# A change to a kernel

A Trainium2 kernel in raw Bass. Each change is traced through the code before it is run; then its result is given, and at the end why.

## The reference

~~~python
import numpy as np
def setup_inputs():
    batch, seq, dim = 32, 512, 1024
    return {
        "x": np.random.randn(batch, seq, dim).astype(np.float32),
    }
def reference(x: np.ndarray) -> np.ndarray:
    relu_x = np.maximum(x, 0)
    return np.sum(relu_x, axis=-1).astype(np.float32)
import numpy as _np_drawn
_drawn = setup_inputs
def setup_inputs():
    _np_drawn.random.seed(29391719)
    return _drawn()
~~~

## The kernel

This version passes the check below.

~~~python
import concourse.bass as bass
from concourse import mybir
P = 128
D = 1024
BIG = 16
NB = 3
REGIONS = [1, 111, 16]
CHUNKS = [[(0, 0, 1), (1, 0, 15)]] + [[(1, 16 * c + 15, 16)] for c in range(6)]
ACT_STEPS = [[16], [7, 9], [7, 9], [7, 9], [4, 5, 7], [3, 4, 5]]
DVE_STEPS = [[16], [7, 4, 5], [7, 4, 5], [7, 4, 5], [4, 5, 7], [3, 4, 5]]
TAIL = [8, 4, 2]
CUT = 912
HEAD = 224
MID = 400
SHARE = 416
def kernel_body(
    nc: bass.Bass,
    x: bass.AP,
    out: bass.AP,
):
    fp32 = mybir.dt.float32
    ALU = mybir.AluOpType
    AF = mybir.ActivationFunctionType
    X = mybir.AxisListType.X
    B, S, _ = x.shape
    J = B * S // P
    NBIG = len(CHUNKS)
    assert BIG * NBIG + sum(TAIL) + 2 == J == sum(REGIONS)
    xr = x.rearrange("b s d -> (b s) d")
    of = out.rearrange("b s -> (b s)")
    start = [sum(REGIONS[:i]) for i in range(len(REGIONS))]
    xv = [
        xr[P * s : P * (s + n), :].rearrange("(p j) d -> p j d", p=P)
        for s, n in zip(start, REGIONS)
    ]
    ov = [of[P * s : P * (s + n)].rearrange("(p j) -> p j", p=P) for s, n in zip(start, REGIONS)]
    buf = nc.alloc_sbuf_tensor("buf", [P, NB, BIG, D], fp32)
    w = D - CUT
    seam = nc.alloc_sbuf_tensor("seam", [P, 2 + w + HEAD + 3], fp32)
    res = nc.alloc_sbuf_tensor("res", [P, J], fp32)
    turned = nc.alloc_sbuf_tensor("turned", [P, 32], fp32)
    aside = nc.alloc_psum_tensor("aside", [P, 4 * D], fp32)
    n_in = NBIG + len(TAIL) + 3
    s_in = [nc.alloc_semaphore(f"s_in{i}") for i in range(n_in)]
    s_act = nc.alloc_semaphore("s_act")
    s_dve = nc.alloc_semaphore("s_dve")
    s_fact = nc.alloc_semaphore("s_fact")
    s_fdve = nc.alloc_semaphore("s_fdve")
    s_half = nc.alloc_semaphore("s_half")
    s_seam = nc.alloc_semaphore("s_seam")
    s_last = nc.alloc_semaphore("s_last")
    s_turn = nc.alloc_semaphore("s_turn")
    s_store = nc.alloc_semaphore("s_store")
    s_out = nc.alloc_semaphore("s_out")
    sp, act, dve = nc.sync, nc.scalar, nc.vector
    NTWO = len(ACT_STEPS)
    done = [sum(map(len, DVE_STEPS[: c + 1])) for c in range(NTWO)]
    tb = NBIG % NB
    code = nc.main_func.blocks[0].instructions
    arrival = next(
        i
        for i, ins in enumerate(code)
        if ins.engine == mybir.EngineType.SP and type(ins).__name__ == "InstDrain"
    )
    for c in range(NBIG + 1):
        if c >= NB:
            sp.wait_ge(s_dve, done[c - NB])
        if c < NBIG:
            i = 0
            for g, j, n in CHUNKS[c]:
                sp.dma_start(
                    out=buf[:, c % NB, i : i + n, :], in_=xv[g][:, j : j + n, :]
                ).then_inc(s_in[c], 16)
                i += n
                if c == 0:
                    code.insert(arrival, code.pop())
                    arrival += 1
    r = 0
    tail = []
    for i, n in enumerate(TAIL):
        sp.dma_start(out=buf[:, tb, r : r + n, :], in_=xv[-1][:, r : r + n, :]).then_inc(
            s_in[NBIG + i], 16
        )
        tail.append((r, n, s_in[NBIG + i]))
        r += n
    rows = xv[-1].rearrange("p j d -> p (j d)")[:, r * D : (r + 2) * D]
    flat = buf[:, tb, r : r + 2, :].rearrange("p j d -> p (j d)")
    first, second, third = [(0, CUT), (D + MID, 2 * D), (D + HEAD, D + MID)]
    for k, (lo, hi) in enumerate((first, second, third)):
        sp.dma_start(out=flat[:, lo:hi], in_=rows[:, lo:hi]).then_inc(
            s_in[NBIG + len(TAIL) + k], 16
        )
    sp.dma_start(out=seam[:, 2 : 2 + w + HEAD], in_=rows[:, CUT : D + HEAD]).then_inc(s_seam, 16)
    sp.wait_ge(s_turn, 1)
    sp.dma_start(
        out=of[0:P].rearrange("(k q) -> k q", q=32), in_=turned[0:P:32, 0:32]
    ).then_inc(s_store, 16)
    sp.wait_ge(s_fact, 1)
    sp.wait_ge(s_fdve, 1)
    sp.wait_ge(s_in[-1], 16)
    sp.dma_start(out=ov[1][:, :], in_=res[:, start[1] : start[2]]).then_inc(s_store, 16)
    def on_act(t, acc, to=None):
        return act.activation(t if to is None else to, t, AF.Relu, accum_out=acc)
    def on_dve(t, acc, to=None):
        return dve.tensor_scalar(
            out=t if to is None else to,
            in0=t,
            scalar1=0.0,
            scalar2=None,
            op0=ALU.max,
            op1=ALU.add,
            accum_out=acc,
        )
    def row(c, i):
        return buf[:, c % NB, i, :], res[:, c * BIG + i : c * BIG + i + 1]
    k = 0
    for c in range(NTWO):
        alone = BIG - sum(ACT_STEPS[c])
        act.wait_ge(s_in[c], 16 * len(CHUNKS[c]))
        r = 0
        ready = []
        for n in ACT_STEPS[c]:
            t = buf[:, c % NB, r : r + n, :]
            act.activation(t, t, AF.Relu).then_inc(s_act, 1)
            k += 1
            ready += [k] * n
            r += n
        for i in range(BIG - alone // 2, BIG):
            on_act(*row(c, i))
        if alone:
            dve.wait_ge(s_in[c], 16 * len(CHUNKS[c]))
            for i in range(BIG - alone, BIG - alone // 2):
                on_dve(*row(c, i))
        r = seen = 0
        for n in DVE_STEPS[c]:
            if ready[r + n - 1] > seen:
                seen = ready[r + n - 1]
                dve.wait_ge(s_act, seen)
            dve.tensor_reduce(
                out=res[:, c * BIG + r : c * BIG + r + n],
                in_=buf[:, c % NB, r : r + n, :],
                axis=X,
                op=ALU.add,
            ).then_inc(s_dve, 1)
            r += n
        if c == 1:
            dve.wait_ge(s_dve, done[c])
            dve.transpose(out=turned[:, :], in_=res[:, 0:32]).then_inc(s_turn, 1)
    j0 = NBIG * BIG
    for c in range(NTWO, NBIG):
        act.wait_ge(s_in[c], 16 * len(CHUNKS[c]))
        dve.wait_ge(s_in[c], 16 * len(CHUNKS[c]))
        for i in range(BIG):
            ins = (on_act if i % 2 else on_dve)(*row(c, i))
            if i >= BIG - 2:
                ins.then_inc(s_fact if i % 2 else s_fdve, 1)
    aside_rows = [aside[:, i * D : (i + 1) * D] for i in range(1, 4)]
    for r, n, s in tail:
        act.wait_ge(s, 16)
        dve.wait_ge(s, 16)
        for i in range(r, r + n):
            t, acc = buf[:, tb, i, :], res[:, j0 + i : j0 + i + 1]
            if (i - r) % 2:
                on_act(t, acc, aside_rows.pop(0) if i >= sum(TAIL) - 5 else None)
            else:
                on_dve(t, acc)
    lo, hi = first
    act.wait_ge(s_in[-3], 16)
    dve.wait_ge(s_in[-3], 16)
    on_act(flat[:, lo : CUT // 2], seam[:, 0:1], aside[:, 0 : CUT // 2]).then_inc(s_half, 1)
    on_dve(flat[:, CUT // 2 : hi], seam[:, 1:2]).then_inc(s_half, 1)
    k = 2 + w
    lo, hi = second
    act.wait_ge(s_in[-2], 16)
    on_act(
        flat[:, lo : lo + SHARE], seam[:, k + HEAD : k + HEAD + 1], aside[:, 512 : 512 + SHARE]
    ).then_inc(s_seam, 1)
    dve.wait_ge(s_in[-2], 16)
    on_dve(flat[:, lo + SHARE : hi], seam[:, k + HEAD + 1 : k + HEAD + 2]).then_inc(s_seam, 1)
    lo, hi = third
    dve.wait_ge(s_in[-1], 16)
    on_dve(flat[:, lo:hi], seam[:, k + HEAD + 2 : k + HEAD + 3]).then_inc(s_seam, 1)
    act.wait_ge(s_seam, 16 + 3)
    act.wait_ge(s_half, 2)
    on_act(seam[:, 0:k], res[:, J - 2 : J - 1], aside[:, 1024 : 1024 + k]).then_inc(s_last, 1)
    dve.wait_ge(s_seam, 16 + 3)
    on_dve(seam[:, k : k + HEAD + 3], res[:, J - 1 : J]).then_inc(s_last, 1)
    sp.wait_ge(s_last, 2)
    sp.dma_start(out=ov[-1][:, :], in_=res[:, start[-1] : J]).then_inc(s_out, 16)
    sp.wait_ge(s_store, 16 * (len(REGIONS) - 1))
    sp.wait_ge(s_out, 16)
_INS = ['x']
_OUTS = [((32, 512), 'float32')]
def kernel(**inputs):
    import numpy as _np
    import concourse.bacc as _bacc
    from concourse import mybir as _mybir
    from concourse.bass_utils import run_bass_kernel_spmd as _run
    nc = _bacc.Bacc("TRN2", target_bir_lowering=False, num_devices=1)
    arrays, args = {}, []
    for name in _INS:
        a = _np.ascontiguousarray(inputs[name])
        if a.dtype.kind in "iu":
            a = a.astype(_np.int64)
        arrays[f"in_{name}_dram"] = a
        args.append(nc.dram_tensor(f"in_{name}_dram", a.shape, _mybir.dt.from_np(a.dtype), kind="ExternalInput").ap())
    for i, (shape, dtype) in enumerate(_OUTS):
        dt = _mybir.dt.from_np(_np.dtype(dtype))
        args.append(nc.dram_tensor(f"out_{i}_dram", shape, dt, kind="ExternalOutput").ap())
    kernel_body(nc, *args)
    r = _run(nc, [arrays], core_ids=[0])
    got = tuple(r.results[0][f"out_{i}_dram"] for i in range(len(_OUTS)))
    return got[0]
~~~

## The check

Each version is built for the chip and then run in the instruction-level simulator with its race detector on. The run must end, and the outputs must be finite and agree with the reference within bounds. A version can fail by a data race, a semaphore race, a deadlock, NaN or inf, wrong values, a read of memory that it has not written, or a refusal by the build. The simulator fills memory that was never written with NaN and refuses most reads of bytes that still belong to an earlier tile. The race detector takes semaphore waits and drains, with what follows from them, as order. Queue order serves between TensorE's matmuls and transposes, except in the row-tile case below; on another engine it does not order a compute instruction's write after an earlier compute instruction's read, whatever the distance. It also counts as data races, when nothing orders them, two engines on one PSUM bank and 32-partition quadrant, reads included; two matmuls from different row tiles of one tiling mode into one bank and quadrant; and two Pool instructions in which different Q7 cores both read or both write the same 16 partitions, the cores being counted from each operand's start partition. A wait on an engine's compute instruction covers its earlier compute instructions. Most reads of SBUF or PSUM bytes last written under another tensor's name are refused, padding included.

## Change 1, to the kernel above

~~~diff
--- before.py
+++ after.py
@@ -9,10 +9,10 @@
 ACT_STEPS = [[16], [7, 9], [7, 9], [7, 9], [4, 5, 7], [3, 4, 5]]
 DVE_STEPS = [[16], [7, 4, 5], [7, 4, 5], [7, 4, 5], [4, 5, 7], [3, 4, 5]]
 TAIL = [8, 4, 2]
-CUT = 912
-HEAD = 224
-MID = 400
-SHARE = 416
+CUT = 704
+HEAD = 72
+LAST = 160
+SHARE = 400
 def kernel_body(
     nc: bass.Bass,
     x: bass.AP,
@@ -36,7 +36,9 @@
     ov = [of[P * s : P * (s + n)].rearrange("(p j) -> p j", p=P) for s, n in zip(start, REGIONS)]
     buf = nc.alloc_sbuf_tensor("buf", [P, NB, BIG, D], fp32)
     w = D - CUT
-    seam = nc.alloc_sbuf_tensor("seam", [P, 2 + w + HEAD + 3], fp32)
+    q = 2 + w
+    e = q + HEAD
+    seam = nc.alloc_sbuf_tensor("seam", [P, e + LAST + 3], fp32)
     res = nc.alloc_sbuf_tensor("res", [P, J], fp32)
     turned = nc.alloc_sbuf_tensor("turned", [P, 32], fp32)
     aside = nc.alloc_psum_tensor("aside", [P, 4 * D], fp32)
@@ -85,12 +87,15 @@
         r += n
     rows = xv[-1].rearrange("p j d -> p (j d)")[:, r * D : (r + 2) * D]
     flat = buf[:, tb, r : r + 2, :].rearrange("p j d -> p (j d)")
-    first, second, third = [(0, CUT), (D + MID, 2 * D), (D + HEAD, D + MID)]
-    for k, (lo, hi) in enumerate((first, second, third)):
-        sp.dma_start(out=flat[:, lo:hi], in_=rows[:, lo:hi]).then_inc(
-            s_in[NBIG + len(TAIL) + k], 16
-        )
-    sp.dma_start(out=seam[:, 2 : 2 + w + HEAD], in_=rows[:, CUT : D + HEAD]).then_inc(s_seam, 16)
+    first, second = (0, CUT), (D + HEAD + LAST, 2 * D)
+    run, last = (CUT, D + HEAD), (D + HEAD, D + HEAD + LAST)
+    for (lo, hi), to, s in (
+        (first, flat[:, first[0] : first[1]], s_in[-3]),
+        (second, flat[:, second[0] : second[1]], s_in[-2]),
+        (run, seam[:, 2:e], s_in[-1]),
+        (last, seam[:, e : e + LAST], s_seam),
+    ):
+        sp.dma_start(out=to, in_=rows[:, lo:hi]).then_inc(s, 16)
     sp.wait_ge(s_turn, 1)
     sp.dma_start(
         out=of[0:P].rearrange("(k q) -> k q", q=32), in_=turned[0:P:32, 0:32]
@@ -169,22 +174,21 @@
     dve.wait_ge(s_in[-3], 16)
     on_act(flat[:, lo : CUT // 2], seam[:, 0:1], aside[:, 0 : CUT // 2]).then_inc(s_half, 1)
     on_dve(flat[:, CUT // 2 : hi], seam[:, 1:2]).then_inc(s_half, 1)
-    k = 2 + w
     lo, hi = second
+    p = e + LAST
     act.wait_ge(s_in[-2], 16)
-    on_act(
-        flat[:, lo : lo + SHARE], seam[:, k + HEAD : k + HEAD + 1], aside[:, 512 : 512 + SHARE]
-    ).then_inc(s_seam, 1)
+    on_act(flat[:, lo : lo + SHARE], seam[:, p : p + 1], aside[:, 512 : 512 + SHARE]).then_inc(
+        s_seam, 1
+    )
     dve.wait_ge(s_in[-2], 16)
-    on_dve(flat[:, lo + SHARE : hi], seam[:, k + HEAD + 1 : k + HEAD + 2]).then_inc(s_seam, 1)
-    lo, hi = third
+    on_dve(flat[:, lo + SHARE : hi], seam[:, p + 1 : p + 2]).then_inc(s_seam, 1)
     dve.wait_ge(s_in[-1], 16)
-    on_dve(flat[:, lo:hi], seam[:, k + HEAD + 2 : k + HEAD + 3]).then_inc(s_seam, 1)
-    act.wait_ge(s_seam, 16 + 3)
+    on_dve(seam[:, q:e], seam[:, p + 2 : p + 3]).then_inc(s_seam, 1)
     act.wait_ge(s_half, 2)
-    on_act(seam[:, 0:k], res[:, J - 2 : J - 1], aside[:, 1024 : 1024 + k]).then_inc(s_last, 1)
+    act.wait_ge(s_in[-1], 16)
+    on_act(seam[:, 0:q], res[:, J - 2 : J - 1], aside[:, 1024 : 1024 + q]).then_inc(s_last, 1)
     dve.wait_ge(s_seam, 16 + 3)
-    on_dve(seam[:, k : k + HEAD + 3], res[:, J - 1 : J]).then_inc(s_last, 1)
+    on_dve(seam[:, e : p + 3], res[:, J - 1 : J]).then_inc(s_last, 1)
     sp.wait_ge(s_last, 2)
     sp.dma_start(out=ov[-1][:, :], in_=res[:, start[-1] : J]).then_inc(s_out, 16)
     sp.wait_ge(s_store, 16 * (len(REGIONS) - 1))
~~~

### Trace

1. The diff, hunk by hunk.
 - Constants: CUT 704, HEAD 72, LAST 160 (new), SHARE 400; MID is gone.
 - `seam` is resized through new names `q` and `e`.
 - The last four input DMAs become `first`, `second`, `run`, `last`, on `s_in[-3]`, `s_in[-2]`, `s_in[-1]`, `s_seam`.
 - Engine tail: partial-sum columns move to `p`, `p+1`, `p+2`. The third VectorE op reads `seam[:, q:e]` instead of `flat`. ScalarE's last op loses `wait_ge(s_seam, 16 + 3)` and gains `wait_ge(s_in[-1], 16)`. The last VectorE op covers `seam[:, e : p + 3]`.

2. Numbers. w = 1024-704 = 320, q = 322, e = 394, p = 394+160 = 554, and `seam` has 557 columns. The highest index used is p+3 = 557, which is in bounds. The growth over 341 columns is 216 x 4 = 864 bytes. Per partition, `buf` takes 196608, `seam` 2228, `res` 512 and `turned` 128, or 199476 in total. The usable space is about 212992, so it fits.

3. Do the four DMAs cover both rows exactly once? `first` = (0, 704), `run` = (704, 1096), `last` = (1096, 1256), `second` = (1256, 2048). They abut and total 2048. Shapes: `run` has 392 columns into `seam[:, 2:394]`, also 392. `last` has 160 into `seam[:, 394:554]`. `first` and `second` go to equal slices of `flat`. The shapes match.

4. Is row J-2 = 126 summed right? ScalarE reduces flat 0:352 to `seam[0]`, and VectorE reduces 352:704 to `seam[1]`. `seam[2:322]` holds columns 704:1024, 320 of them. `on_act(seam[:, 0:q], ...)` applies Relu to the two partials and 320 raw values. The partials are sums of non-negative values, so Relu leaves them alone. The total is 352+352+320 = 1024 elements.

5. Is row J-1 = 127 summed right? `seam[322:394]` holds 1024:1096, 72 elements, reduced to `seam[556]`. `second` is 1256:2048: ScalarE takes 1256:1656 (400) into `seam[554]`, and VectorE takes 1656:2048 (392) into `seam[555]`. The final op covers `seam[394:557]`, which is 160 raw values and three partials. 72+400+392+160 = 1024, so nothing is lost or doubled.

6. Does ScalarE's last op still have every order it needs without `s_seam`? It reads `seam[0]` (own accumulator), `seam[1]` (VectorE's accumulator) and `seam[2:322]` (DMA `run`). `act.wait_ge(s_half, 2)` needs both half ops, since each adds 1 and no other line increments `s_half`. That orders the two accumulators, including the same-engine read after write. `act.wait_ge(s_in[-1], 16)` is the full count of `run`; the Trainium skill's DMA page states that only the full 16 means all data landed. No other DMA shares that semaphore.

7. Does that op's PSUM output overlap an earlier write? It writes `aside[1024:1346]`. Tail rows sent aside are those with i >= 9 and an odd offset: i = 9, 11, 13, into 1024:2048, 2048:3072 and 3072:4096. Row 9 overlaps, written by ScalarE itself. Row 9's op precedes the half op whose `s_half` increment is waited for, and a wait on an engine's compute instruction covers its earlier compute instructions. The output is ordered. The `second` op goes to 512:912, apart from both 0:352 and 1024:1346. Only ScalarE touches `aside`, so no two engines meet on a bank. The ends 352, 912 and 1346 stay in their own 512-element banks.

8. New access: VectorE `on_dve(seam[:, q:e], seam[:, p + 2 : p + 3])` runs in place. The bytes 322:394 come from `run`, and `dve.wait_ge(s_in[-1], 16)` stands directly before it. Could it collide with ScalarE's reading of 0:322 at the same time? The ranges meet at 322 without overlap. Could it collide with DMA `last`, possibly still in flight? That writes 394:554, so it is disjoint, as is the accumulator at 556. All operands are fp32 in SBUF from partition 0, which is legal for VectorE.

9. Last VectorE op, reading and writing 394:557. Contributions to `s_seam` are 16 from `last`, 1 from ScalarE's `second`, 1 from VectorE's `second` and 1 from the `q:e` op: 19. `dve.wait_ge(s_seam, 16 + 3)` needs all of them, so no subset can meet it. It orders the DMA and the columns 554, 555 and 556. It is now the only waiter on this semaphore. The early waits on `s_in` use dedicated semaphores, so no ambiguous increment arises.

10. Slot reuse under the shrunk `flat` writes: tb = 7 % 3 = 1, previously chunk 4. The wait at c = 7 is on `done[4]`, VectorE's reductions of chunk 4. Each follows ScalarE's in-place Relu through `s_act`, and ACT_STEPS[4] sums to 16, so no row is done alone. The `flat` ranges read, 0:704 and 1256:2048, are exactly those loaded under `s_in[-3]` and `s_in[-2]`. The holes 704:1256 are never read.

11. Hang check. SP issues all four DMAs before `wait_ge(s_turn, 1)`, so the engines' inputs do not depend on later SP waits. SP's `wait_ge(s_in[-1], 16)` now refers to `run`, already issued. ScalarE issues its `second` op before its final waits, so VectorE's 19 can be reached. ScalarE's `s_half` 2 needs only VectorE's early half. `s_last` reaches 2 and there is no cycle.

12. Names: `MID` and `third` have no remaining user, and the last `k` uses are replaced by `q`, `e` and `p`. The loop's `s` and `to` are not read later at outer level before being rebound. `first`, `second`, `lo` and `hi` are defined before the tail uses them.

13. Final store: `sp.wait_ge(s_last, 2)` covers the last ScalarE and VectorE ops and their earlier ones, so `res[112:128]` is complete. VectorE's wait at 19 also brings DMA `last` in before the end.

14. Weighing: no fault was found. The riskiest new access is ScalarE's final read of `seam[0:322]` after losing the `s_seam` wait; `act.wait_ge(s_half, 2)` together with `act.wait_ge(s_in[-1], 16)` closes it. The forecast is a pass.

Verdict before the run: it passes the check (chance of passing: 95 in 100).

### Result

The version passed the check.

## Why change 1 passed

A near version gave wrong values:

~~~text
output 0 (32, 512): relative error 3.765e-02 (under 2e-2 is asked for); farthest at (30, 462): 295.2582092285156 for 443.8163146972656
~~~

From that version to this one:

~~~diff
--- before.py
+++ after.py
@@ -37,6 +37,6 @@
     buf = nc.alloc_sbuf_tensor("buf", [P, NB, BIG, D], fp32)
     w = D - CUT
-    k = 2 + w
-    e = k + HEAD
+    q = 2 + w
+    e = q + HEAD
     seam = nc.alloc_sbuf_tensor("seam", [P, e + LAST + 3], fp32)
     res = nc.alloc_sbuf_tensor("res", [P, J], fp32)
@@ -184,8 +184,8 @@
     on_dve(flat[:, lo + SHARE : hi], seam[:, p + 1 : p + 2]).then_inc(s_seam, 1)
     dve.wait_ge(s_in[-1], 16)
-    on_dve(seam[:, k:e], seam[:, p + 2 : p + 3]).then_inc(s_seam, 1)
+    on_dve(seam[:, q:e], seam[:, p + 2 : p + 3]).then_inc(s_seam, 1)
     act.wait_ge(s_half, 2)
     act.wait_ge(s_in[-1], 16)
-    on_act(seam[:, 0:k], res[:, J - 2 : J - 1], aside[:, 1024 : 1024 + k]).then_inc(s_last, 1)
+    on_act(seam[:, 0:q], res[:, J - 2 : J - 1], aside[:, 1024 : 1024 + q]).then_inc(s_last, 1)
     dve.wait_ge(s_seam, 16 + 3)
     on_dve(seam[:, e : p + 3], res[:, J - 1 : J]).then_inc(s_last, 1)
~~~

It holds because the split column is held under a name that nothing rebinds. `q = 2 + w` gives 322 near the top, and `e = q + HEAD` gives 394. Between there and the last ops the code runs `k = 0` and then `k += 1` once per entry of `ACT_STEPS`, which is 1+2+2+2+3+3 = 13 times. `q` is not assigned again, so `seam[:, 0:q]` and `seam[:, q:e]` meet at 322, where row J-2 ends.

The near version used `k` for both jobs. By the tail `k` was 13, while `e`, computed early, stayed 394. ScalarE then summed `seam[:, 0:13]`: two partials and 11 raw values, so 309 of row J-2's 1024 elements were missing. VectorE's `seam[:, 13:394]` added those 309 to row J-1.

The message fits. (30, 462) is flat index 15822; minus 14336 it is 1486, and 1486 = 92·16 + 14, so local row 14, which is J-2. The value is too small, 295.26 for 443.82. The earlier kernel also reused `k`, but its own `k = 2 + w` stood after the counting loop. The rule comes from the code: Python uses a name's latest binding. The numbers 13 and 309 are counted from the printed lines; the message names only the output.

The trace in hindsight. The forecast was right. Steps 4 and 5 decided it, with both rows summing to 1024 elements at the split 322, backed by the waits in steps 6 and 9. Step 12 says "the last `k` uses are replaced by `q`, `e` and `p`" but does not mention that `k = 0` and `k += 1` would have left 13, nor check that `q` and `e` are not rebound in between; that is the real risk, closed only implicitly. Step 2 is false in "The highest index used is p+3 = 557": 557 is the exclusive end, the highest column read or written is 556. The pass settles the removed `s_seam` wait on ScalarE and the reuse of `aside` for the checker; the chip was not run.

To carry over. When a change moves a size such as `2 + w` from just before its use to the top of a kernel, list every later assignment to that name, loop counters included, and evaluate each slice with the value held where it is used.
